# A change to a kernel

A Trainium2 kernel in raw Bass. Each change is traced through the code before it is run; then its result is given, and at the end why.

## The inputs

From the reference program:

~~~python
D_MODEL = 1024
BATCH = 1
SEQ = 512
DEPTH = 1
C_CONV = 512
CONV_WIDTH = 31
RW_HEADS = 8
RW_HEAD_DIM = 64
RW_WIDTH = RW_HEADS * RW_HEAD_DIM
LORA_W = 32
LORA_A = 32
LORA_G = 96
N_BRANCH = 2
PK_HEADS = 8
PK_DIM = 256
PK_HALF = PK_DIM // 2
N_KEYS = 128
N_EXPERTS = N_KEYS * N_KEYS
PK_TOPK = 16
EXPERT_BLOCK = 128
NORM_EPS = 1e-6
LN_EPS = 1e-5
GN_EPS = 64e-5
COL_CONV = 2 * C_CONV
COL_RKV = 3 * RW_WIDTH
COL_LORA = LORA_W + LORA_A + LORA_G
COL_GATE = N_BRANCH * D_MODEL
D_IN = COL_CONV + COL_RKV + COL_LORA + COL_GATE
kernel_name = 'hybrid_conv_rwkv7_peer_block'
_drawn_inputs = setup_inputs
def setup_inputs(seed: int = 0) -> dict:
    key = jax.random.key(seed)
    ks = jax.random.split(key, 40)
    f32 = jnp.float32
    L = DEPTH
    def nrm(k, shape, std):
        return jax.random.normal(k, shape, f32) * std
    def ones_noise(k, shape, base=1.0):
        return base + 0.05 * jax.random.normal(k, shape, f32)
    return {
        'x': jax.random.normal(ks[0], (BATCH, SEQ, D_MODEL), f32),
        'norm_mix_g': ones_noise(ks[1], (L, D_MODEL)),
        'w_in': nrm(ks[2], (L, D_MODEL, D_IN), D_MODEL ** -0.5),
        'conv_dw': nrm(ks[3], (L, CONV_WIDTH, C_CONV), CONV_WIDTH ** -0.5),
        'conv_dw_b': nrm(ks[4], (L, C_CONV), 0.02),
        'conv_ln_g': ones_noise(ks[5], (L, C_CONV)),
        'conv_ln_b': nrm(ks[6], (L, C_CONV), 0.02),
        'conv_pw': nrm(ks[7], (L, C_CONV, D_MODEL), C_CONV ** -0.5),
        'conv_pw_b': nrm(ks[8], (L, D_MODEL), 0.02),
        'rw_mu': jax.random.uniform(ks[9], (L, COL_RKV + COL_LORA), f32),
        'rw_w0': jax.random.uniform(ks[10], (L, RW_WIDTH), f32, -5.0, -1.0),
        'rw_w2': nrm(ks[11], (L, LORA_W, RW_WIDTH), 0.3 * LORA_W ** -0.5),
        'rw_a0': nrm(ks[12], (L, RW_WIDTH), 0.1),
        'rw_a2': nrm(ks[13], (L, LORA_A, RW_WIDTH), LORA_A ** -0.5),
        'rw_g2': nrm(ks[14], (L, LORA_G, RW_WIDTH), LORA_G ** -0.5),
        'rw_k_k': ones_noise(ks[15], (L, RW_WIDTH), 0.85),
        'rw_k_a': ones_noise(ks[16], (L, RW_WIDTH)),
        'rw_r_k': nrm(ks[17], (L, RW_HEADS, RW_HEAD_DIM), 0.1),
        'rw_gn_g': ones_noise(ks[18], (L, RW_WIDTH)),
        'rw_gn_b': nrm(ks[19], (L, RW_WIDTH), 0.02),
        'rw_w_o': nrm(ks[20], (L, RW_WIDTH, D_MODEL), RW_WIDTH ** -0.5),
        'w_out': nrm(ks[21], (L, D_MODEL, D_MODEL), D_MODEL ** -0.5),
        'norm_ffn_g': ones_noise(ks[22], (L, D_MODEL)),
        'peer_wq': nrm(ks[23], (L, D_MODEL, PK_HEADS * PK_DIM), D_MODEL ** -0.5),
        'peer_keys': nrm(ks[24], (L, PK_HEADS, 2, N_KEYS, PK_HALF), PK_HALF ** -0.5),
        'peer_u': nrm(ks[25], (L, N_EXPERTS, D_MODEL), D_MODEL ** -0.5),
        'peer_v': nrm(ks[26], (L, N_EXPERTS, D_MODEL), 0.25),
        'norm_f_g': ones_noise(ks[27], (D_MODEL,)),
    }
def setup_inputs(seed=0):
    import zlib
    import numpy as np
    out = dict(_drawn_inputs(seed))
    spreads = {}
    factors = {'conv_dw_b': 3.136,
     'conv_ln_b': 4.842,
     'conv_pw_b': 3.677,
     'rw_w2': 5.589,
     'rw_a0': 3.529,
     'rw_k_k': 12.095,
     'rw_gn_g': 3.119,
     'rw_gn_b': 15.329,
     'conv_ln_g': 3.101,
     'norm_ffn_g': 3.207}
    for name, (base, spread) in spreads.items():
        noise = np.random.default_rng([zlib.crc32(name.encode()), seed]).standard_normal(out[name].shape)
        drawn = base * np.exp(spread * noise) if base else spread * noise
        out[name] = __import__('jax').numpy.asarray(drawn.astype(out[name].dtype))
    for name, factor in factors.items():
        out[name] = (out[name] * factor).astype(out[name].dtype)
    return out
~~~

## The kernel

This version passes the check below. Parts that the changes do not touch are left out, as marked.

~~~python
from contextlib import ExitStack
import numpy as np
import concourse.bass as bass
from concourse import mybir
F32 = mybir.dt.float32
F32R = mybir.dt.float32r
U32 = mybir.dt.uint32
ALU = mybir.AluOpType
ACT = mybir.ActivationFunctionType
AX = mybir.AxisListType
P = 128
D, T = 1024, 512
DC = D // P
CB = 512 // P
TAPS = 31
HEADS, HD = 8, 64
CHUNK = 64
TT = T // P
LW, LA, LG = 32, 32, 96
PKH, TOPK, NK = 8, 16, 128
NORM_EPS, LN_EPS, GN_EPS = 1e-6, 1e-5, 64e-5
C_ID, C_M1024, C_M512, C_HEAD1, C_HEADM, C_STRICT, C_INCL, C_E1, C_E1T, C_E2, C_E4, C_E8, C_E16, C_E32, \
    C_IOTA = range(15)
NCONST = 15
VEC = [("gmix", DC), ("dw", CB * TAPS), ("dwb", CB), ("lng", CB), ("lnb", CB), ("pwb", DC), ("mu", 12),
       ("mua", 1), ("mub", 1), ("w0", CB), ("a0", CB), ("kk", CB), ("ka", CB), ("rk", CB), ("gng", CB),
       ("gnb", CB), ("gffn", DC), ("gf", DC), ("eps", 3)]
VOFF = {}
# ... lines 29 to 32 left out
NVEC = _o
W_RKV, W_CONV, W_MIX, W_OUT, W_Q = 0, 12, 20, 44, 52
NW = 68
WRAW, WSPL = 4, 2
MIX_ORDER = [("a", 0), ("b", 0), ("a", 1), ("b", 1)]
for _d in range(DC):
    MIX_ORDER += [("p", _d)] + ([("a", _d + 2), ("b", _d + 2)] if _d + 2 < DC else [])
G = 4
PRE = 2
NG = NK // G
T_W = 32
NTB = T // T_W
NPRE = PRE * NG
KB = 1024
def build(nc, xT, consts, reset, vecs, wlora, wall, w2a2, g2, keysT, uT, v_tab, w_dram, g_dram, yT):
    def at(name, kb, shape, dt=F32):
        return nc.alloc_sbuf_tensor_at(name, shape, dt, offset=16512 + int(kb * KB))
# ... lines 50 to 60 left out
    glu = at("glu", 72, [P, CB, TAPS - 1 + T])
    cy = at("cy", 81, [P, CB, T])
# ... lines 63 to 91 left out
    bb = at("bb", 131, [P, CB, P])
    sqh = at("sqh", 133, [P, CB, P])
    pend = at("pend", 202, [P, 2, CB, 2])
    tok = [at(n, 135 + 4 * i, [P, 2, CB * P]) for i, n in enumerate(["v_tok", "be_tok", "ke_tok", "nkt_tok"])]
    v_tok, be_tok, ke_tok, nkt_tok = tok
    lt = at("lt", 151, [P, 2, 4, P])
    nn = at("nn", 155, [P, 2, 4, P])
    xx = at("xx", 159, [P, 2, 4, P])
    mak = at("mak", 163, [P, 2, 4, P])
    nt = at("nt", 167, [P, 2, 2, 4, P])
    mrb = at("mrb", 175, [P, 2, 2, 4, P])
    mrk = at("mrk", 183, [P, 2, 2, 4, P])
    w1t = at("w1t", 191, [P, 2, CB, P])
    mv = at("mv", 195, [P, 2, 512])
    sa = at("sa", 199, [P, 512])
    state = at("state", 203, [P, CB, P])
    sdec = at("sdec", 205, [P, CB, P])
    yt = r_in
    bonus = k_in
    cyH = at("cyH", 125, [P, CB, T], F32R)
    cyL = at("cyL", 133, [P, CB, T], F32R)
    oH = at("oH", 157, [P, CB, T], F32R)
    oL = at("oL", 165, [P, CB, T], F32R)
    mixH = at("mixH", 173, [P, DC, T], F32R)
    mixL = at("mixL", 44, [P, DC, T], F32R)
    sga = at("sga", 60, [P, 2, T])
# ... lines 118 to 163 left out
    def C(i):
        return cst[:, i, :]
    def vc(name, i=0, n=1, rows=P):
        o = VOFF[name] + i
        return vec[0:rows, o:o + n]
    def bc1(a, n):
        return a.unsqueeze(2).broadcast_to([P, a.shape[1], n, a.shape[2]])
    def bc2(a, n):
        return a.unsqueeze(3).broadcast_to([P, a.shape[1], a.shape[2], n])
    def bc(col, n):
        return col.unsqueeze(2).broadcast_to([P, col.shape[1], n])
    with ExitStack() as ctx:
        def sem(name):
            return ctx.enter_context(nc.semaphore(name))
        bank = [ctx.enter_context(nc.psum_tensor(f"bank{i}", [P, 512], F32)) for i in range(8)]
# ... lines 179 to 182 left out
        s_cst, s_x, s_lora, s_small, s_keys = (sem(n) for n in
                                               ["cst_loaded", "x_loaded", "lora_loaded", "small_loaded",
                                                "keys_loaded"])
# ... lines 186 to 188 left out
        dve_order, act_order, pool_order = sem("dve_order"), sem("act_order"), sem("pool_order")
        h_split = sem("h_split")
        sq_ready, sq_used = sem("sq_ready"), sem("sq_used")
        zero_ready = sem("zero_ready")
        shift_ready, rkv_ready = sem("shift_ready"), sem("rkv_ready")
        lora_shifted, lora_ready = sem("lora_shifted"), sem("lora_ready")
        conv_out, cy_sq = sem("conv_out"), sem("cy_sq")
# ... lines 196 to 201 left out
        hl_again, ysq_ready, o_ready, h_again = (sem(n) for n in ["hl_again", "ysq_ready", "o_ready", "h_again"])
        mix_ready, xr_loaded = sem("mix_ready"), sem("xr_loaded")
# ... lines 204 to 219 left out
        def wait_filled(eng, name):
            eng.wait_ge(filled[turn[name][0]], turn[name][1])
        def wait_taken(eng, name):
            eng.wait_ge(taken[turn[name][0]], turn[name][2])
        def fill_sem(name):
            return filled[turn[name][0]]
        def take_sem(name):
            return taken[turn[name][0]]
        def ps(name):
            return bank[turn[name][0]]
        @block.tensor
        def _(pe):
            def begin(name, b):
                if takes[b]:
                    pe.wait_ge(taken[b], takes[b])
                fills[b] += 1
                takes[b] += 1
                turn[name] = (b, fills[b], takes[b])
                return bank[b]
            def mm(out, lhsT, rhs, start=True, stop=True):
                return pe.matmul(out, lhsT, rhs, start=start, stop=stop, skip_group_check=True)
            def mm3(out, lH, lL, rH, rL, first, last):
                mm(out, lH, rH, first, False)
                mm(out, lH, rL, False, False)
                return mm(out, lL, rH, False, last)
            def project(name, b, n, xH, xL):
                o = begin(name, b)
                pe.wait_ge(wl_ready, n + 1)
                for c in range(DC):
                    last = mm3(o[:, :], wH[:, n % WSPL, c, :], wL[:, n % WSPL, c, :], xH[:, c, :], xL[:, c, :],
                               c == 0, c == DC - 1)
                last.then_inc(fill_sem(name), 1)
            def mean_square(name, b, sqt, nth):
                o = begin(name, b)
                fills[b] -= 1
                for c in range(DC):
                    pe.wait_ge(sq_ready, nth * DC + c + 1)
                    mm(o[:, :], C(C_M1024), sqt[:, c % 2, :], c == 0, c == DC - 1).then_inc(sq_used, 1)
# ... lines 258 to 286 left out
            def tile_bank():
                ring[0] += 1
                return ring[0] % 5
            def low_rank(t):
                ts_ = slice(t * P, (t + 1) * P)
                for name, r0, r1 in (("zw", 0, LW), ("za", LW, LW + LA)):
                    o = begin(f"{name}{t}", tile_bank())
                    for i in range(CB):
                        last = mm(o[:, i * P:(i + 1) * P], w2a2_s[r0:r1, i * P:(i + 1) * P], lwa[r0:r1, ts_])
                    last.then_inc(fill_sem(f"{name}{t}"), 1)
            def head_sum(name, s, t):
                o = begin(f"{name}{t}", tile_bank())
                pe.wait_ge(s, t + 1)
                mm(o[:, :], C(C_HEAD1), sqh[:, :, :].rearrange("p a b -> p (a b)")).then_inc(
                    fill_sem(f"{name}{t}"), 1)
            def token_major(t):
                pe.wait_ge(feats_ready, t + 1)
                for name, src in (("nkt", nkt[:, t % 2]), ("v", v_in[:, :, t * P:(t + 1) * P]),
                                  ("be", be[:, t % 2]), ("ke", ke[:, t % 2])):
                    o = begin(f"{name}T{t}", tile_bank())
                    for i in range(CB):
                        last = pe.transpose(o[:, i * P:(i + 1) * P], src[:, i, :], C(C_ID))
                    last.then_inc(fill_sem(f"{name}T{t}"), 1)
            def products(t):
                pe.wait_ge(feats_ready, t + 1)
                f = {"n": nkt, "b": bh, "k": kh, "r": rt}
                for name, l, r in (("M", "n", "b"), ("MT", "b", "n"), ("ak", "k", "n"), ("rb", "b", "r"),
                                   ("rq", "k", "r")):
                    for par in range(2):
                        rows = slice(HD * par, HD * par + HD)
                        o = begin(f"{name}{par}_{t}", tile_bank())
                        for i in range(CB):
                            last = mm(o[:, i * P:(i + 1) * P], f[l][rows, t % 2, i, :], f[r][rows, t % 2, i, :])
                        last.then_inc(fill_sem(f"{name}{par}_{t}"), 1)
            def invert(t):
                for lv in range(5):
                    for par in range(2):
                        o = begin(f"X{lv}{par}_{t}", tile_bank())
                        wait_taken(pe, f"MT{par}_{t}")
                        wait_taken(pe, f"M{par}_{t}" if lv == 0 else f"N{lv - 1}{par}_{t}")
                        for i in range(4):
                            last = mm(o[:, i * P:(i + 1) * P], lt[:, par, i, :], nn[:, par, i, :])
# ... lines 329 to 342 left out
            def solved(t):
                o = begin(f"W1{t}", tile_bank())
                wait_taken(pe, f"nktT{t}")
                for par in range(2):
                    wait_taken(pe, f"NT4{par}_{t}")
                    for i in range(CB):
                        c = (2 * i + par) * HD
                        last = mm(o[HD * par:HD * par + HD, i * P:(i + 1) * P], nkt_tok[:, t % 2, c:c + HD],
                                  nt[:, t % 2, par, i, :])
                last.then_inc(fill_sem(f"W1{t}"), 1)
                o = begin(f"MV{t}", tile_bank())
                wait_taken(pe, f"vT{t}")
                for par in range(2):
                    wait_taken(pe, f"ak{par}_{t}")
                    for i in range(CB):
                        c = (2 * i + par) * HD
                        last = mm(o[:, c:c + HD], mak[:, par, i, :], v_tok[:, t % 2, c:c + HD])
                last.then_inc(fill_sem(f"MV{t}"), 1)
            def chunk(c):
                t, rows = c // 2, slice(CHUNK * (c % 2), CHUNK * (c % 2) + CHUNK)
                o = begin(f"SA{c}", 5)
                wait_taken(pe, f"MV{t}")
                wait_taken(pe, f"W1{t}")
                for par in range(2):
                    for i in range(CB):
                        q = (2 * i + par) * HD
                        mm(o[rows, q:q + HD], nt[:, t % 2, par, i, rows], mv[:, t % 2, q:q + HD],
                           par == 0 and i == 0, False)
                if c:
                    wait_taken(pe, f"ST{c - 1}")
                else:
                    pe.wait_ge(state_ready, 1)
                for i in range(CB):
                    last = mm(o[rows, i * P:(i + 1) * P], w1t[:, t % 2, i, rows], state[:, i, :], False, i == CB - 1)
                last.then_inc(fill_sem(f"SA{c}"), 1)
                st = begin(f"ST{c}", 6)
                wait_taken(pe, f"keT{t}")
                for i in range(CB):
                    q = slice(i * P, (i + 1) * P)
                    mm(st[:, q], ke_tok[rows, t % 2, q], v_tok[rows, t % 2, q], i == 0, False)
                y = begin(f"Y{c}", 7)
                for i in range(CB):
                    mm(y[:, i * CHUNK:(i + 1) * CHUNK], state[:, i, :], rt[:, t % 2, i, rows], i == 0, False)
                wait_taken(pe, f"beT{t}")
                wait_taken(pe, f"SA{c}")
                for i in range(CB):
# ... lines 389 to 434 left out
            for i in range(CB):
                o = begin(f"gmean{i}", 0)
                mm(o[:, :], C(C_HEADM), yt[:, i, :]).then_inc(filled[0], 1)
                if i in (1, 3):
                    mix_block(2 + i // 2)
                o = begin(f"gvar{i}", 1)
                pe.wait_ge(ysq_ready, i + 1)
                mm(o[:, :], C(C_HEADM), gsq[:, :]).then_inc(filled[1], 1)
                o = begin(f"gate{i}", 2)
                mm(o[:, :], g2_s[:, i * P:(i + 1) * P], lgs[:, :]).then_inc(filled[2], 1)
            pe.wait_ge(o_ready, CB)
            pe.wait_ge(cy_ready, CB)
# ... lines 447 to 454 left out
            def key_scores(m):
                o = begin(f"sc{m}", 1 + m % 2)
                wait_taken(pe, f"q{m}")
                for t in range(TT):
                    last = mm(o[:, t * P:(t + 1) * P], qt[:, m % 2, t * P:(t + 1) * P], keys[:, m, :])
                last.then_inc(fill_sem(f"sc{m}"), 1)
# ... lines 461 to 465 left out
            def scores(n, s, quarter=None):
                if not quarter:
                    pe.wait_ge(ul_ready, n + 1)
                    pe.wait_ge(gelu_ready, n + 1)
                for c in range(DC) if quarter is None else (2 * quarter, 2 * quarter + 1):
                    last = mm3(bank[4 + s][:, :], uH[:, s, c, :], uL[:, s, c, :], h2H[:, c, :], h2L[:, c, :],
                               c == 0, c == DC - 1)
                if c == DC - 1:
                    last.then_inc(scores_done, 1)
# ... lines 475 to 514 left out
            def group(q, par, more):
                for sweep in range(2):
                    for g in range(G):
                        unit(q, par, G * sweep + g)
                    if more:
                        scores(NPRE + 2 * (q + 1) + sweep, sweep)
# ... lines 521 to 544 left out
            def load_u(row, slot):
                src = uT[row] if isinstance(row, int) else uT[bass.ds(row, 1)].rearrange("o p c n -> p (o c) n")
                sp.dma_start(uraw[:, slot, :, :], src).then_inc(u_loaded[slot], 16)
            def pre_row(i, j):
                return 2 * G * i + G * (j // 2) + j % 2
            def load_v(q, u):
                g, half = u % G, u // G
                sp.dma_start(vraw[:, half, g, :], v_tab[bass.ds((G * q + g) * P, P), half * 512:(half + 1) * 512]
                             ).then_inc(v_loaded[u], 16)
            def load_wg(q, par):
                sp.dma_start(wg[:, par], w_dram[:, :, bass.ds(q * G, G), :].rearrange("b p e t -> p b e t")
                             ).then_inc(wg_loaded[par], 16)
                sp.dma_start(gl[:, par], g_dram[bass.ds(q * PRE, PRE)].rearrange("n p t -> p n t")
                             ).then_inc(wg_loaded[par], 16)
            def store_g(n, s):
                sp.wait_ge(gelu_ready, n + 3)
                dst = g_dram[n] if isinstance(n, int) else g_dram[bass.ds(n, 1)].rearrange("n p t -> p (n t)")
                sp.dma_start(dst, ge[:, s, :]).then_inc(g_stored[s], 16)
# ... lines 563 to 573 left out
            def beside_w(i, last):
                for j in range(4):
                    n = NPRE // 2 + 4 * i + j
                    sp.wait_ge(ul_ready, n + 1)
                    load_u(G * (j // 2) + PRE + j % 2 if last else pre_row(NPRE // 8 + i + 1, j), j)
                    if j % 2:
                        sp.wait_ge(wst_ready, 2 + 16 * i + 8 * (j // 2) + 8)
                        b = j // 2
                        sp.dma_start(w_dram[bass.ds(2 * i + b, 1)].rearrange("b p e t -> p (b e) t"),
                                     wst[:, b, :, :]).then_inc(wst_stored[b], 16)
                    store_g(n, j % 2)
# ... lines 585 to 592 left out
            def group_loads(q, par, more):
                for s in range(2):
                    if more:
                        sp.wait_ge(ul_ready, NPRE + 2 * q + s + 1)
                        load_u(G * (q + 2) + PRE + s, 2 * par + s)
                    for u in range(4 * s, 4 * s + 4):
                        sp.wait_ge(vl_ready, 2 * G * q + u + 1)
                        load_v(q + 1, u)
                    if s == 0 and more:
                        sp.wait_ge(act_ready, G * q + G)
                        load_wg(q + 2, par)
# ... lines 604 to 613 left out
        def _(act):
            def fn(out, in_, f, **kw):
                return act.activation(out, in_, f, **kw)
            def root(out, name, k):
                return fn(out, ps(name)[:, :], ACT.Sqrt, bias=vc("eps", k))
            def wjob(n):
                if n < W_MIX:
                    return f"w{n}"
                if n < W_OUT:
                    kind, d = MIX_ORDER[n - W_MIX]
                    return {"a": "ga", "b": "gb", "p": "wo"}[kind] + str(d)
                return f"wout{n - W_OUT}" if n < W_Q else f"q{n - W_Q}"
            def split_h(n):
                if n >= NW:
                    return
                act.wait_ge(w_loaded[n % WRAW], 16 * (n // WRAW + 1))
                if n >= WSPL:
                    wait_filled(act, wjob(n - WSPL))
                fn(wH[:, n % WSPL, :, :], wraw[:, n % WRAW, :, :], ACT.Copy).then_inc(wh_ready, 1)
# ... lines 633 to 654 left out
            for n in range(12):
# ... lines 656 to 658 left out
                else:
                    act.wait_ge(lora_shifted, 2)
                fn(shift[:, n % 2, 1:], ps(f"w{n}")[:, :], ACT.Copy).then_inc(take_sem(f"w{n}"), 1)
                split_h(n + 2)
            for i in range(CB):
                n = W_CONV + 2 * i
                wait_filled(act, f"w{n}")
                if i:
                    wait_taken(act, f"w{n - 1}")
                fn(sgb[:, :], ps(f"w{n}")[:, :], ACT.Sigmoid).then_inc(take_sem(f"w{n}"), 1)
                if n + 3 < W_MIX:
                    split_h(n + 2)
                    split_h(n + 3)
            def conv_squares():
                for i in range(CB):
                    if i < CB - 1:
                        act.wait_ge(cy_norm, i + 1)
                    else:
                        wait_taken(act, "cmean")
                    fn(glu[:, i, 0:T], cy[:, i, :], ACT.Square).then_inc(cy_sq, 1)
            def decay_and_a(t):
                for name, dst, col in (("zw", ld, "w0"), ("za", aa, "a0")):
                    wait_filled(act, f"{name}{t}")
                    if t:
                        act.wait_ge(feats_ready, t)
                    for i in range(CB):
                        last = fn(dst[:, i, :], ps(f"{name}{t}")[:, i * P:(i + 1) * P], ACT.Sigmoid,
                                  bias=vc(col, i))
                    last.then_inc(take_sem(f"{name}{t}"), 1)
            def kk_squares(t):
                act.wait_ge(kn_ready, t + 1)
                if t:
                    wait_filled(act, f"rk{t - 1}")
                fn(sqh[:, :, :], kn[:, :, :], ACT.Square).then_inc(sqk_ready, 1)
            def root_and_exps(t):
                wait_taken(act, f"kn{t}")
                fn(be[:, t % 2], be[:, t % 2], ACT.Sqrt).then_inc(kn_root, 1)
                act.wait_ge(cum_ready, t + 1)
                fn(em[:, :, :], bb[:, :, :], ACT.Exp, scale=-1.0)
                fn(ep[:, :, :], bb[:, :, :], ACT.Exp)
                fn(ex[:, :, :], ex[:, :, :], ACT.Exp).then_inc(exps_ready, 1)
            def token_copies(t):
                for name, dst in (("nkt", nkt_tok), ("v", v_tok), ("be", be_tok), ("ke", ke_tok)):
                    wait_filled(act, f"{name}T{t}")
                    if t >= 2:
                        wait_filled(act, f"Y{2 * t - 3}")
                    fn(dst[:, t % 2, :], ps(f"{name}T{t}")[:, :], ACT.Copy).then_inc(take_sem(f"{name}T{t}"), 1)
            def chunk_copies(c):
                rows = slice(CHUNK * (c % 2), CHUNK * (c % 2) + CHUNK)
                wait_filled(act, f"SA{c}")
                if c:
                    wait_filled(act, f"Y{c - 1}")
                fn(sa[rows, :], ps(f"SA{c}")[rows, :], ACT.Copy).then_inc(take_sem(f"SA{c}"), 1)
                wait_filled(act, f"Y{c}")
                fn(yt[:, :, c * CHUNK:(c + 1) * CHUNK],
                   ps(f"Y{c}")[:, 0:CB * CHUNK].rearrange("p (a b) -> p a b", b=CHUNK), ACT.Copy).then_inc(
                       take_sem(f"Y{c}"), 1)
            decay_and_a(0)
            kk_squares(0)
            root_and_exps(0)
            token_copies(0)
            for t in range(TT):
                more = t + 1 < TT
                if more:
                    decay_and_a(t + 1)
                wait_filled(act, f"W1{t}")
                if t >= 2:
                    wait_filled(act, f"Y{2 * t - 3}")
                fn(w1t[:, t % 2, :, :], ps(f"W1{t}")[:, :].rearrange("p (a b) -> p a b", b=P), ACT.Copy).then_inc(
                    take_sem(f"W1{t}"), 1)
                wait_filled(act, f"MV{t}")
                fn(mv[:, t % 2, :], ps(f"MV{t}")[:, :], ACT.Copy).then_inc(take_sem(f"MV{t}"), 1)
                if more:
                    kk_squares(t + 1)
                chunk_copies(2 * t)
                if more:
                    root_and_exps(t + 1)
                chunk_copies(2 * t + 1)
                if more:
                    token_copies(t + 1)
            split_h(W_MIX)
            split_h(W_MIX + 1)
            for c in range(DC):
                fn(hH[:, c, :], h[:, c, :], ACT.Copy).then_inc(h_again, 1)
            conv_squares()
            def gate(k):
                kind, d = MIX_ORDER[k]
                name = f"g{kind}{d}"
                wait_filled(act, name)
                if d >= 2:
                    act.wait_ge(mix_ready, 2 * (d - 1))
                fn((sga if kind == "a" else sgw)[:, d % 2, :], ps(name)[:, :], ACT.Sigmoid).then_inc(
                    take_sem(name), 1)
                split_h(W_MIX + k + 2)
# ... lines 753 to 765 left out
            for i in range(CB):
                act.wait_ge(cy_norm, CB - 1 + i + 1)
                fn(glu[:, i, 0:T], cy[:, i, :], ACT.Sigmoid).then_inc(cy_sig, 1)
            for k in range(4, len(MIX_ORDER)):
                if MIX_ORDER[k][0] == "p":
# ... lines 771 to 784 left out
            for m in range(2 * PKH):
                wait_filled(act, f"q{m}")
                if m >= 2:
                    wait_filled(act, f"sc{m - 2}")
                fn(qt[:, m % 2, :], ps(f"q{m}")[:, :], ACT.Copy).then_inc(take_sem(f"q{m}"), 1)
                split_h(W_Q + m + 2)
            def u_high(n, lap, slot):
                act.wait_ge(u_loaded[slot], 16 * lap + 16)
                if not (isinstance(n, int) and n < 2):
                    act.wait_ge(scores_done, n - 1)
                fn(uH[:, slot % 2, :, :], uraw[:, slot, :, :], ACT.Copy).then_inc(uh_ready, 1)
            def gelu(n, s):
                act.wait_ge(scores_done, n + 1)
                fn(ge[:, s, :], bank[4 + s][:, :], ACT.Gelu).then_inc(gelu_ready, 1)
            def ahead(n0, i, j):
                u_high(n0 + 4 * i + j + 1, n0 // 4 + i + (j + 1) // 4, (j + 1) % 4)
# ... lines 801 to 822 left out
            def w_batches(i, j):
                for b in range(4):
                    act.wait_ge(wmm_done, 4 + 16 * i + 4 * j + b + 1)
                    o = 4 * (4 * (j % 2) + b)
                    fn(wst[:, j // 2, :, o:o + 4].rearrange("p e t -> p t e"),
                       bank[6 + b % 2][:, :].rearrange("p (t e) -> p t e", t=4), ACT.Copy).then_inc(wst_ready, 1)
            def beside_w(i, first):
                for j in range(4):
                    if not first and j % 2 == 0:
                        act.wait_ge(wst_stored[j // 2], 16 * i)
                    w_batches(i, j)
                    ahead(NPRE // 2, i, j + 1)
                    act.wait_ge(g_stored[j % 2], 16 * (NPRE // 4 + 2 * i + j // 2))
                    gelu(NPRE // 2 + 4 * i + j, j % 2)
# ... lines 837 to 840 left out
            def a_high(q, par, g):
                act.wait_ge(act_ready, G * q + g + 1)
                fn(aH[:, par * G + g, :], af[:, g % 2, :], ACT.Copy).then_inc(ah_ready, 1)
            def v_high(q, u):
                act.wait_ge(v_loaded[u], 16 * q + 16)
                if not (isinstance(q, int) and q == 0 and u < 4):
                    prev_q, pu = (q, u - 4) if u >= 4 else (q - 1, u + 4)
                    if pu % G == G - 1:
                        act.wait_ge(sweep_done, 8 * prev_q + 4 * (pu // G) + 4)
                    else:
                        act.wait_ge(unit_done, 6 * prev_q + 3 * (pu // G) + pu % G + 1)
                fn(vH[:, u % 4, :], vraw[:, u // G, u % G, :], ACT.Copy).then_inc(vh_ready, 1)
            def own_gelu(q, s):
                if isinstance(q, int) and q == 0:
                    act.wait_ge(g_stored[s], 16 * NPRE // 2)
                else:
                    act.wait_ge(act_ready, G * (q - 1) + PRE + s + 1)
                gelu(NPRE + 2 * q + s, s)
# ... lines 859 to 893 left out
        def _(dve):
            count = [0]
            def tick(ins):
                count[0] += 1
                ins.then_inc(dve_order, 1)
            def after():
                dve.wait_ge(dve_order, count[0])
            tt, tsc, stt = dve.tensor_tensor, dve.tensor_scalar, dve.scalar_tensor_tensor
            def split_l(n):
                if n >= NW:
                    return
                dve.wait_ge(wh_ready, n + 1)
                tt(wL[:, n % WSPL, :, :], wraw[:, n % WRAW, :, :], wH[:, n % WSPL, :, :], ALU.subtract).then_inc(
                    wl_ready, 1)
            tick(dve.memset(shift[:, :, 0:1], 0.0))
            dve.memset(glu[:, :, 0:TAPS - 1], 0.0).then_inc(zero_ready, 1)
            dve.wait_ge(s_cst, 48)
            tick(tsc(omka[:, :], vc("ka", 0, CB), -1.0, 1.0, ALU.mult, ALU.add))
            dve.wait_ge(s_x, 16)
# ... lines 913 to 927 left out
            after()
            stt(sgb[0:64, :], sdiff[0:64, :], vc("mua", 0, 1, 64), shift[0:64, 0, 1:], ALU.mult, ALU.add).then_inc(
                lora_shifted, 1)
            dve.wait_ge(lora_shifted, 1)
# ... lines 932 to 935 left out
            after()
            stt(sgb[0:LG, :], sdiff[0:LG, :], vc("mub", 0, 1, LG), shift[0:LG, 1, 1:], ALU.mult, ALU.add).then_inc(
                lora_shifted, 1)
            for n in range(12):
# ... lines 940 to 942 left out
                after()
                stt(dst[:, n % 4, :], sdiff[:, :], vc("mu", n), shift[:, n % 2, 1:], ALU.mult, ALU.add).then_inc(
                    rkv_ready, 1)
                dve.wait_ge(rkv_ready, n + 1)
                split_l(n + 2)
            dve.wait_ge(zero_ready, 1)
            for i in range(CB):
                n = W_CONV + 2 * i
                wait_taken(dve, f"w{n}")
                wait_filled(dve, f"w{n + 1}")
                tt(glu[:, i, TAPS - 1:], ps(f"w{n + 1}")[:, :], sgb[:, :], ALU.mult).then_inc(take_sem(f"w{n + 1}"), 1)
                if n + 3 < W_MIX:
                    split_l(n + 2)
                    split_l(n + 3)
            wait_taken(dve, f"w{W_MIX - 1}")
            done_taps, last_tap = [0], [0]
            def taps(k):
                for _ in range(k):
                    if done_taps[0] == CB * TAPS:
                        return
                    i, j = divmod(done_taps[0], TAPS)
                    done_taps[0] += 1
                    if j == 0:
                        ins = tsc(cy[:, i, :], glu[:, i, 0:T], vc("dw", i * TAPS), vc("dwb", i), ALU.mult, ALU.add)
                    else:
                        dve.wait_ge(dve_order, last_tap[0])
                        ins = stt(cy[:, i, :], glu[:, i, j:j + T], vc("dw", i * TAPS + j), cy[:, i, :],
                                  ALU.mult, ALU.add)
                    if j < TAPS - 1:
                        tick(ins)
                        last_tap[0] = count[0]
                    else:
                        ins.then_inc(conv_out, 1)
            dve.memset(state[:, :, :], 0.0).then_inc(state_ready, 1)
            def flat(a):
                return a.rearrange("p a b -> p (a b)")
            def masked(name, dst, mask, par):
                wait_filled(dve, name)
                m = C(mask).unsqueeze(1).broadcast_to([P, 4, P])
                tt(dst, ps(name)[:, :].rearrange("p (a b) -> p a b", b=P), m, ALU.mult).then_inc(take_sem(name), 1)
            def decays(t):
                tsl, s = slice(t * P, (t + 1) * P), t % 2
                wait_taken(dve, f"zw{t}")
                tick(tsc(flat(ld[:, :, :]), flat(ld[:, :, :]), -float(np.exp(-0.5)), None, ALU.mult))
                after()
# ... lines 988 to 991 left out
                tt(flat(ex[:, :, :]), flat(bb[:, :, :]), flat(ld[:, :, :]), ALU.subtract).then_inc(cum_ready, 1)
                tt(kn[:, :, :], k_in[:, :, tsl], bc(vc("kk", 0, CB), P), ALU.mult).then_inc(kn_ready, 1)
                wait_taken(dve, f"za{t}")
                for i in range(CB):
# ... lines 996 to 999 left out
                wait_filled(dve, f"kn{t}")
                tsc(flat(be[:, s]), ps(f"kn{t}")[:, :], 1e-24, None, ALU.max).then_inc(take_sem(f"kn{t}"), 1)
                after()
            def keys_and_rates(t):
                tsl, s = slice(t * P, (t + 1) * P), t % 2
                for i in range(CB):
                    ins = stt(sqh[:, i, :], r_in[:, i, tsl], vc("rk", i), k2[:, i, :], ALU.mult, ALU.mult)
                ins.then_inc(rk_ready, 1)
                dve.wait_ge(kn_root, t + 1)
                tick(dve.reciprocal(flat(be[:, s]), flat(be[:, s])))
# ... lines 1010 to 1017 left out
            def scaled(t):
                tsl, s = slice(t * P, (t + 1) * P), t % 2
                tick(tt(kh[:, s], k2[:, :, :], em[:, :, :], ALU.mult))
                tick(dve.tensor_copy(pend[:, s], ep[:, :, CHUNK - 1::CHUNK]))
                after()
                tick(tt(bh[:, s], bb[:, :, :], em[:, :, :], ALU.mult))
                wait_filled(dve, f"rk{t}")
                tt(bonus[:, :, tsl], ps(f"rk{t}")[:, :].rearrange("p (a b) -> p a b", b=P), v_in[:, :, tsl],
                   ALU.mult).then_inc(take_sem(f"rk{t}"), 1)
                after()
                for src, dst in ((bh, be), (kh, ke)):
                    for i in range(CB):
                        pe_ = pend[:, s, i, :].unsqueeze(2).broadcast_to([P, 2, CHUNK])
                        ins = tt(dst[:, s, i, :].rearrange("p (c n) -> p c n", n=CHUNK),
                                 src[:, s, i, :].rearrange("p (c n) -> p c n", n=CHUNK), pe_, ALU.mult)
                ins.then_inc(feats_ready, 1)
            def masks_and_inverse(t):
                s = t % 2
                ident4 = C(C_ID).unsqueeze(1).broadcast_to([P, 4, P])
                for par in range(2):
                    name = f"M{par}_{t}"
                    wait_filled(dve, name)
                    tick(tt(xx[:, par], ps(name)[:, :].rearrange("p (a b) -> p a b", b=P),
                            C(C_E1).unsqueeze(1).broadcast_to([P, 4, P]), ALU.mult))
                    after()
                    tt(nn[:, par], xx[:, par], ident4, ALU.add).then_inc(take_sem(name), 1)
                    taps(1)
                for par in range(2):
                    name = f"MT{par}_{t}"
                    wait_filled(dve, name)
                    tick(tt(lt[:, par], ps(name)[:, :].rearrange("p (a b) -> p a b", b=P),
                            C(C_STRICT).unsqueeze(1).broadcast_to([P, 4, P]), ALU.mult))
                    after()
                    tick(tt(nt[:, s, par], lt[:, par], C(C_E1T).unsqueeze(1).broadcast_to([P, 4, P]), ALU.mult))
                    after()
                    tt(nt[:, s, par], nt[:, s, par], ident4, ALU.add).then_inc(take_sem(name), 1)
                    taps(1)
                for name, dst, mask in (("ak", mak, C_STRICT), ("rb", mrb, C_INCL), ("rq", mrk, C_INCL)):
                    for par in range(2):
                        masked(f"{name}{par}_{t}", dst[:, par] if dst is mak else dst[:, s, par], mask, par)
                        taps(1)
                for lv in range(5):
                    for par in range(2):
                        masked(f"X{lv}{par}_{t}", xx[:, par], (C_E2, C_E4, C_E8, C_E16, C_E32)[lv], par)
                        taps(1)
                    for par in range(2):
                        for name, dst in ((f"N{lv}{par}_{t}", nn[:, par]), (f"NT{lv}{par}_{t}", nt[:, s, par])):
                            if name not in turn:
                                continue
                            wait_filled(dve, name)
                            wait_filled(dve, f"NT{lv}{par}_{t}")
                            tt(dst, ps(name)[:, :].rearrange("p (a b) -> p a b", b=P), dst, ALU.add).then_inc(
                                take_sem(name), 1)
                        taps(1)
            def new_state(c):
                s = (c // 2) % 2
                if c:
                    wait_taken(dve, f"ST{c - 1}")
                else:
                    dve.wait_ge(state_ready, 1)
                tick(tt(sdec[:, :, :], state[:, :, :], bc(pend[:, s, :, c % 2], P), ALU.mult))
                after()
                wait_filled(dve, f"ST{c}")
                wait_filled(dve, f"SA{c}")
                wait_filled(dve, f"Y{c}")
                for par in range(2):
                    rows = slice(HD * par, HD * par + HD)
                    ins = tt(state[rows, :, rows],
                             ps(f"ST{c}")[rows, :].rearrange("p (a b) -> p a b", b=P)[:, :, rows],
                             sdec[rows, :, rows], ALU.add)
                ins.then_inc(take_sem(f"ST{c}"), 1)
            decays(0)
            keys_and_rates(0)
            scaled(0)
            for t in range(TT):
                masks_and_inverse(t)
                if t + 1 < TT:
                    decays(t + 1)
                new_state(2 * t)
                if t + 1 < TT:
                    keys_and_rates(t + 1)
                new_state(2 * t + 1)
                if t + 1 < TT:
                    scaled(t + 1)
            taps(CB * TAPS)
            for c in range(DC):
                dve.wait_ge(h_again, c + 1)
                tt(hL[:, c, :], h[:, c, :], hH[:, c, :], ALU.subtract).then_inc(hl_again, 1)
            split_l(W_MIX)
            split_l(W_MIX + 1)
            dve.wait_ge(conv_out, CB)
            wait_filled(dve, "cmean")
            for i in range(CB):
                tt(cy[:, i, :], cy[:, i, :], ps("cmean")[:, :], ALU.subtract).then_inc(
                    cy_norm if i < CB - 1 else take_sem("cmean"), 1)
            wait_taken(dve, "cmean")
            split_l(W_MIX + 2)
# ... lines 1115 to 1118 left out
            for i in range(CB):
                tick(tt(cy[:, i, :], cy[:, i, :], rs[:, :], ALU.mult))
                after()
                tsc(cy[:, i, :], cy[:, i, :], vc("lng", i), vc("lnb", i), ALU.mult, ALU.add).then_inc(cy_norm, 1)
            for i in range(CB):
                wait_filled(dve, f"gmean{i}")
                tt(yt[:, i, :], yt[:, i, :], ps(f"gmean{i}")[:, :], ALU.subtract).then_inc(take_sem(f"gmean{i}"), 1)
                if i in (1, 3):
                    split_l(W_MIX + 4 + i // 2)
# ... lines 1128 to 1136 left out
                wait_filled(dve, f"gate{i}")
                tt(yt[:, i, :], yt[:, i, :], ps(f"gate{i}")[:, :], ALU.mult).then_inc(take_sem(f"gate{i}"), 1)
                wait_taken(dve, f"gate{i}")
                tick(dve.tensor_copy(oH[:, i, :], yt[:, i, :]))
                after()
                tt(oL[:, i, :], yt[:, i, :], oH[:, i, :], ALU.subtract).then_inc(o_ready, 1)
            for i in range(CB):
# ... lines 1144 to 1147 left out
                after()
                tt(cyL[:, i, :], cy[:, i, :], cyH[:, i, :], ALU.subtract).then_inc(cy_ready, 1)
            dve.wait_ge(o_ready, CB)
            for k in range(4, len(MIX_ORDER)):
# ... lines 1152 to 1156 left out
                wait_filled(dve, f"pw{d}")
                stt(ma[:, :], ps(f"pw{d}")[:, :], vc("pwb", d), sga[:, d % 2, :], ALU.add, ALU.mult).then_inc(
                    take_sem(f"pw{d}"), 1)
                wait_taken(dve, f"gb{d}")
                wait_filled(dve, f"wo{d}")
                tt(mb[:, :], ps(f"wo{d}")[:, :], sgw[:, d % 2, :], ALU.mult).then_inc(take_sem(f"wo{d}"), 1)
                wait_taken(dve, f"pw{d}")
                wait_taken(dve, f"wo{d}")
# ... lines 1165 to 1185 left out
            for m in range(2 * PKH):
# ... lines 1187 to 1189 left out
                S = [ps(f"sc{m}")[:, t * P:(t + 1) * P] for t in range(TT)]
# ... lines 1191 to 1254 left out
            def u_low(n, slot):
                dve.wait_ge(uh_ready, n + 1)
                tt(uL[:, slot % 2, :, :], uraw[:, slot, :, :], uH[:, slot % 2, :, :], ALU.subtract).then_inc(
                    ul_ready, 1)
# ... lines 1259 to 1270 left out
            def weigh(q, lap, par, g):
                if g == 0:
                    dve.wait_ge(wg_loaded[par], 32 * lap + 32)
                if g >= PRE:
                    dve.wait_ge(gelu_ready, NPRE + 2 * q + g - PRE + 3)
                if not (isinstance(q, int) and q == 0 and g < 2):
                    dve.wait_ge(al_ready, G * q + g - 1)
                src = gl[:, par, g, :] if g < PRE else ge[:, g - PRE, :]
                tt(af[:, g % 2, :].rearrange("p (b t) -> p b t", t=T_W), src.rearrange("p (b t) -> p b t", t=T_W),
                   wg[:, par, :, g, :], ALU.mult).then_inc(act_ready, 1)
            def a_low(q, par, g):
                dve.wait_ge(ah_ready, G * q + g + 1)
                tt(aL[:, par * G + g, :], af[:, g % 2, :], aH[:, par * G + g, :], ALU.subtract).then_inc(al_ready, 1)
            def v_low(q, u):
                dve.wait_ge(vh_ready, 2 * G * q + u + 1)
                tt(vL[:, u % 4, :], vraw[:, u // G, u % G, :], vH[:, u % 4, :], ALU.subtract).then_inc(vl_ready, 1)
            def add_up(q, sweep):
                for j in range(4):
                    dve.wait_ge(sweep_done, 8 * q + 4 * sweep + j + 1)
                    dst = x1[:, 4 * sweep + j, :]
                    tt(dst, bank[j][:, :], dst, ALU.add).then_inc(acc_added, 1)
            dve.sem_inc(acc_added, 4)
            u_low(NPRE + 1, 1)
# ... lines 1294 to 1329 left out
            step(NG // 2 - 1, 0, True)
            step(NG // 2 - 1, 1, False)
            dve.wait_ge(acc_added, 4 + 8 * NG)
            wait_taken(dve, "ms3")
            tick(dve.reciprocal(rs3[:, :], rs3[:, :]))
            after()
            for c in range(DC):
                if c >= 2:
                    dve.wait_ge(y_stored[c % 2], 16 * (c // 2))
                stt(yo[:, c % 2, :], x1[:, c, :], vc("gf", c), rs3[:, :], ALU.mult, ALU.mult).then_inc(y_ready, 1)
        @block.gpsimd
        def _(pool):
            pool.wait_ge(hl_again, DC)
            pool.dma_start(x1[:, :, :], xT).then_inc(xr_loaded, 16)
            wait_taken(pool, f"wout{DC - 1}")
            pool.dma_start(keys[:, :, :], keysT).then_inc(s_keys, 16)
            def u_low(n, slot):
                pool.wait_ge(uh_ready, n + 1)
                pool.tensor_tensor(uL[:, slot % 2, :, :], uraw[:, slot, :, :], uH[:, slot % 2, :, :],
                                   ALU.subtract).then_inc(ul_ready, 1)
            u_low(0, 0)
            with pool.Fori(0, NPRE // 8) as i:
                for j in range(4):
                    u_low(4 * i + j + 1, (j + 1) % 4)
            for t in range(TT):
                wait_taken(pool, f"e2T{t}")
            with pool.Fori(0, NPRE // 8) as i:
                pool.tensor_copy(e2s[:, :], et[:, 1, bass.ds(2 * T_W * i, 2 * T_W)]).then_inc(pool_order, 1)
                pool.wait_ge(pool_order, i + 1)
                for j in range(4):
                    for b in range(4):
                        pool.wait_ge(wmm_done, 16 * i + 4 * j + b + 1)
                        pool.sem_inc(batch_begun, 1)
                        for k in range(3):
                            tok = 16 * j + 4 * b + k
                            ins = pool.tensor_scalar(oh2[:, b, k, :], C(C_IOTA), e2s[:, tok:tok + 1], None,
                                                     ALU.is_equal)
                        ins.then_inc(oh2_ready, 1)
                pool.wait_ge(oh2_ready, 16 * i + 16)
def constants():
    i, j = np.arange(P)[:, None], np.arange(P)[None, :]
# ... lines 1371 to 1383 left out
def columns(v):
    return np.asarray(v).reshape(-1, P).T
def kernel(x, norm_mix_g, w_in, conv_dw, conv_dw_b, conv_ln_g, conv_ln_b, conv_pw, conv_pw_b,
# ... lines 1387 to 1390 left out
    def pad(v):
        return np.pad(np.asarray(v), (0, P - len(v)))[:, None]
    def blocks(w):
        w = np.asarray(w)
        return w.reshape(w.shape[0] // P, P, w.shape[1] // P, P).transpose(2, 1, 0, 3)
# ... lines 1396 to 1408 left out
    dw = np.asarray(conv_dw)[0].reshape(TAPS, CB, P).transpose(2, 1, 0).reshape(P, CB * TAPS)
# ... lines 1410 to 1431 left out
    for name, a in arrays.items():
        arrays[name] = a = np.ascontiguousarray(a)
        args[name] = nc.dram_tensor(name, a.shape, mybir.dt.from_np(a.dtype), kind="ExternalInput").ap()
    args["w_dram"] = nc.dram_tensor("w_dram", (NTB, P, NK, T_W), F32, kind="Internal").ap()
    args["g_dram"] = nc.dram_tensor("g_dram", (NPRE, P, T), F32, kind="Internal").ap()
    args["yT"] = nc.dram_tensor("yT", (DC, P, T), F32, kind="ExternalOutput").ap()
# ... lines 1438 to 1441 left out
~~~

## The check

Each version is built for the chip and then run in the instruction-level simulator with its race detector on. The run must end, and the outputs must be finite and agree with the reference within bounds. A version can fail by a data race, a semaphore race, a deadlock, NaN or inf, wrong values, a read of memory that it has not written, or a refusal by the build. The simulator fills memory that was never written with NaN and refuses most reads of bytes that still belong to an earlier tile.

## Change 1, to the kernel above

~~~diff
--- before.py
+++ after.py
@@ -101,8 +101,9 @@
     nt = at("nt", 167, [P, 2, 2, 4, P])
     mrb = at("mrb", 175, [P, 2, 2, 4, P])
     mrk = at("mrk", 183, [P, 2, 2, 4, P])
-    w1t = at("w1t", 191, [P, 2, CB, P])
-    mv = at("mv", 195, [P, 2, 512])
+    w1t = at("w1t", 191, [P, CB, P])
+    mv = at("mv", 193, [P, 512])
+    tapped = at("tapped", 195, [P, 2, T])
     sa = at("sa", 199, [P, 512])
     state = at("state", 203, [P, CB, P])
     sdec = at("sdec", 205, [P, CB, P])
@@ -366,14 +367,14 @@
                 for par in range(2):
                     for i in range(CB):
                         q = (2 * i + par) * HD
-                        mm(o[rows, q:q + HD], nt[:, t % 2, par, i, rows], mv[:, t % 2, q:q + HD],
+                        mm(o[rows, q:q + HD], nt[:, t % 2, par, i, rows], mv[:, q:q + HD],
                            par == 0 and i == 0, False)
                 if c:
                     wait_taken(pe, f"ST{c - 1}")
                 else:
                     pe.wait_ge(state_ready, 1)
                 for i in range(CB):
-                    last = mm(o[rows, i * P:(i + 1) * P], w1t[:, t % 2, i, rows], state[:, i, :], False, i == CB - 1)
+                    last = mm(o[rows, i * P:(i + 1) * P], w1t[:, i, rows], state[:, i, :], False, i == CB - 1)
                 last.then_inc(fill_sem(f"SA{c}"), 1)
                 st = begin(f"ST{c}", 6)
                 wait_taken(pe, f"keT{t}")
@@ -722,12 +723,12 @@
                 if more:
                     decay_and_a(t + 1)
                 wait_filled(act, f"W1{t}")
-                if t >= 2:
-                    wait_filled(act, f"Y{2 * t - 3}")
-                fn(w1t[:, t % 2, :, :], ps(f"W1{t}")[:, :].rearrange("p (a b) -> p a b", b=P), ACT.Copy).then_inc(
+                if t:
+                    wait_filled(act, f"Y{2 * t - 1}")
+                fn(w1t[:, :, :], ps(f"W1{t}")[:, :].rearrange("p (a b) -> p a b", b=P), ACT.Copy).then_inc(
                     take_sem(f"W1{t}"), 1)
                 wait_filled(act, f"MV{t}")
-                fn(mv[:, t % 2, :], ps(f"MV{t}")[:, :], ACT.Copy).then_inc(take_sem(f"MV{t}"), 1)
+                fn(mv[:, :], ps(f"MV{t}")[:, :], ACT.Copy).then_inc(take_sem(f"MV{t}"), 1)
                 if more:
                     kk_squares(t + 1)
                 chunk_copies(2 * t)
@@ -955,24 +956,6 @@
                     split_l(n + 2)
                     split_l(n + 3)
             wait_taken(dve, f"w{W_MIX - 1}")
-            done_taps, last_tap = [0], [0]
-            def taps(k):
-                for _ in range(k):
-                    if done_taps[0] == CB * TAPS:
-                        return
-                    i, j = divmod(done_taps[0], TAPS)
-                    done_taps[0] += 1
-                    if j == 0:
-                        ins = tsc(cy[:, i, :], glu[:, i, 0:T], vc("dw", i * TAPS), vc("dwb", i), ALU.mult, ALU.add)
-                    else:
-                        dve.wait_ge(dve_order, last_tap[0])
-                        ins = stt(cy[:, i, :], glu[:, i, j:j + T], vc("dw", i * TAPS + j), cy[:, i, :],
-                                  ALU.mult, ALU.add)
-                    if j < TAPS - 1:
-                        tick(ins)
-                        last_tap[0] = count[0]
-                    else:
-                        ins.then_inc(conv_out, 1)
             dve.memset(state[:, :, :], 0.0).then_inc(state_ready, 1)
             def flat(a):
                 return a.rearrange("p a b -> p (a b)")
@@ -1041,7 +1024,6 @@
                             C(C_E1).unsqueeze(1).broadcast_to([P, 4, P]), ALU.mult))
                     after()
                     tt(nn[:, par], xx[:, par], ident4, ALU.add).then_inc(take_sem(name), 1)
-                    taps(1)
                 for par in range(2):
                     name = f"MT{par}_{t}"
                     wait_filled(dve, name)
@@ -1051,15 +1033,12 @@
                     tick(tt(nt[:, s, par], lt[:, par], C(C_E1T).unsqueeze(1).broadcast_to([P, 4, P]), ALU.mult))
                     after()
                     tt(nt[:, s, par], nt[:, s, par], ident4, ALU.add).then_inc(take_sem(name), 1)
-                    taps(1)
                 for name, dst, mask in (("ak", mak, C_STRICT), ("rb", mrb, C_INCL), ("rq", mrk, C_INCL)):
                     for par in range(2):
                         masked(f"{name}{par}_{t}", dst[:, par] if dst is mak else dst[:, s, par], mask, par)
-                        taps(1)
                 for lv in range(5):
                     for par in range(2):
                         masked(f"X{lv}{par}_{t}", xx[:, par], (C_E2, C_E4, C_E8, C_E16, C_E32)[lv], par)
-                        taps(1)
                     for par in range(2):
                         for name, dst in ((f"N{lv}{par}_{t}", nn[:, par]), (f"NT{lv}{par}_{t}", nt[:, s, par])):
                             if name not in turn:
@@ -1068,7 +1047,6 @@
                             wait_filled(dve, f"NT{lv}{par}_{t}")
                             tt(dst, ps(name)[:, :].rearrange("p (a b) -> p a b", b=P), dst, ALU.add).then_inc(
                                 take_sem(name), 1)
-                        taps(1)
             def new_state(c):
                 s = (c // 2) % 2
                 if c:
@@ -1099,7 +1077,6 @@
                 new_state(2 * t + 1)
                 if t + 1 < TT:
                     scaled(t + 1)
-            taps(CB * TAPS)
             for c in range(DC):
                 dve.wait_ge(h_again, c + 1)
                 tt(hL[:, c, :], h[:, c, :], hH[:, c, :], ALU.subtract).then_inc(hl_again, 1)
@@ -1339,7 +1316,23 @@
                 stt(yo[:, c % 2, :], x1[:, c, :], vc("gf", c), rs3[:, :], ALU.mult, ALU.mult).then_inc(y_ready, 1)
         @block.gpsimd
         def _(pool):
+            pool.wait_ge(s_cst, 48)
+            pool.wait_ge(zero_ready, 1)
+            steps = 0
+            for i in range(CB):
+                wait_taken(pool, f"w{W_CONV + 2 * i + 1}")
+                for j in range(TAPS):
+                    dst = cy[:, i, :] if j == 0 else tapped[:, j % 2, :]
+                    pool.tensor_scalar(dst, glu[:, i, j:j + T], vc("dw", i * TAPS + j), vc("dwb", i) if j == 0 else None,
+                                       ALU.mult, *([ALU.add] if j == 0 else [])).then_inc(pool_order, 1)
+                    steps += 1
+                    if j:
+                        pool.wait_ge(pool_order, steps)
+                        ins = pool.tensor_tensor(cy[:, i, :], cy[:, i, :], tapped[:, j % 2, :], ALU.add)
+                        ins.then_inc(pool_order if j < TAPS - 1 else conv_out, 1)
+                        steps += j < TAPS - 1
             pool.wait_ge(hl_again, DC)
+            pool.wait_ge(conv_out, CB)
             pool.dma_start(x1[:, :, :], xT).then_inc(xr_loaded, 16)
             wait_taken(pool, f"wout{DC - 1}")
             pool.dma_start(keys[:, :, :], keysT).then_inc(s_keys, 16)
@@ -1355,7 +1348,7 @@
                 wait_taken(pool, f"e2T{t}")
             with pool.Fori(0, NPRE // 8) as i:
                 pool.tensor_copy(e2s[:, :], et[:, 1, bass.ds(2 * T_W * i, 2 * T_W)]).then_inc(pool_order, 1)
-                pool.wait_ge(pool_order, i + 1)
+                pool.wait_ge(pool_order, i + steps + 1)
                 for j in range(4):
                     for b in range(4):
                         pool.wait_ge(wmm_done, 16 * i + 4 * j + b + 1)
~~~

### Trace

1. The diff, hunk by hunk.
 - Allocation: `w1t` becomes [P, CB, P] at 191, `mv` becomes [P, 512] at 193, and a new `tapped` [P, 2, T] sits at 195.
 - `chunk`: `mv` and `w1t` lose the `t % 2` index.
 - ACT scan loop: the guard changes from Y{2t-3} for t >= 2 to Y{2t-1} for t >= 1.
 - DVE: `taps`, its calls and the final `taps(CB * TAPS)` go.
 - GpSimd: 124 `tensor_scalar` and 120 `tensor_tensor` instructions are added. They read `glu`, write `tapped` and `cy`, and raise `pool_order` and `conv_out`.
 - GpSimd: `pool.wait_ge(conv_out, CB)` is added before the x1 load, and the e2s wait becomes `i + steps + 1`.

2. Bytes between the printed neighbours. `w1t` is 4*128*4 = 2048 bytes, 191 to 193. `mv` is 2048 bytes, 193 to 195. `tapped` is 2*512*4 = 4096 bytes, 195 to 199, and `sa` starts at 199. The scan's own tensors do not overlap.

3. Does a single-buffered `w1t`/`mv` lose data? Its readers are the SA matmuls of chunks 2t and 2t+1. For t=1 ACT waits for Y1. PE issues SA1 before Y1, and the Trainium skill (the TensorE page) says matmuls complete in program order, so Y1 filled means SA1 has read both tensors. The same holds at t=3 with Y5. The wait also covers `mv`, written next on ACT. The new content is guarded by `wait_taken(pe, f"MV{t}")` and `wait_taken(pe, f"W1{t}")`.

4. Could the stronger wait deadlock? At t=1 ACT has already run `chunk_copies(1)`, which contains `wait_filled(act, f"Y{c}")` with c=1. The new wait is met on arrival, so it blocks nothing new.

5. Pool operands: `glu`, `cy`, `tapped` and `vec` are fp32 SBUF tensors, so no PSUM operand reaches GpSimd. `vc("dw", ...)` is a [P, 1] scalar, a form the passing code already gives the pool with `e2s[:, tok:tok + 1]`. `s_cst` at 48 is the same wait that DVE uses before reading `vec`.

6. Is `glu` ready? The pool waits `zero_ready` for the left 30 columns and `wait_taken(pool, f"w{W_CONV + 2 * i + 1}")`. That semaphore is raised by `tt(glu[:, i, TAPS - 1:], ...)` itself, for the same i. The tap j=30 reads columns 30 to 541, inside 542. This closes.

7. Count `pool_order`. With i=0: j=0 gives 1. At j=1 the product gives 2, there is a wait for 2, and the sum gives 3. At j=2 the product gives 4 and a wait for 4 covers the first sum. At j=30 the product gives 60 and the sum goes to `conv_out`. So there are 60 steps per block and 240 in all. The later wait at i=0 is for 241, which is exactly 240 plus the tensor_copy, and the last at i=7 is for 248.

8. WAR on `tapped`: j=3 writes slot 1, last read by the j=1 sum, which the wait at j=2 covers. Across blocks, the j=30 sum of block 0 reads slot 0 and raises only `conv_out`, while block 1's j=2 product writes slot 0. Before that product the pool has waited for block 1's j=1 product. That product is issued after the j=30 sum, works on the same partitions and so the same cores. The passing code leans on the same fact, as only the last of three `oh2` writes raises `oh2_ready`. No fault is found here.

9. Consumers of `cy`: DVE waits `conv_out` at CB before `tt(cy[:, i, :], cy[:, i, :], ps("cmean"), ...)`. ACT's squares overwrite `glu` only after `cy_norm` or cmean taken, both later. `conv_out` still totals 4. conv_stats is left out. The arithmetic is the same product and sum.

10. The lifetime of bytes 195 to 199 now changes. `mv` was touched only in the scan, after `wait_taken(dve, f"w{W_MIX - 1}")`, thus after w19. `tapped` is written once w13 is taken, while PE still has w14 to w19 to project. Its last write can come after the scan, since nothing in the scan waits for the pool. Is anything else live in 195 to 199 then?

11. The allocations of `hH`, `hL`, `wraw`, `wH`, `wL`, `x1` and `h` are in lines left out, so only packing can speak. ACT rewrites `hH` and DVE rewrites `hL` after the scan (`h_again`, `hl_again`), which means that both were overlaid by scan tensors. Each is a whole split copy of `h`, [P, 8, 512] in 4 bytes, so 16 KiB.

12. Both must stay intact during the gate projections, beside `cyH` 125-133, `cyL` 133-141, `oH` 157-165, `oL` 165-173, `mixH` 173-189, `mixL` 44-60, `sga` from 60, `glu` from 72 and `cy` 81-89. The usable end is (229376-16512)/1024 = 207.9. Gaps of 16 KiB or more are 0-44, 89-125, 141-157 and 189-207.9.

13. Range 0-44 may carry constants (7.5), vectors (0.8), `wraw` 16, `wH` 8 and `wL` 8, about 40. Range 89-125 would have to hold `r_in`, `k_in` and `v_in` (24 during the projections), leaving 12. The two split copies then fit only at 141-157 and in 189-207.9. A 16 KiB tensor there covers 195-199 wherever it starts. If the weights sit there instead, they too are live during w14 to w19. Only `x1` there would be harmless, and then a split copy has no evident home. This is inference from sizes, not a printed address.

14. Follow it. The pool passes `wait_taken` for w13 and writes `tapped[:, 1, :]` at j=1. PE at that time issues w14 or later, reading `xH[:, c, :]` and `xL[:, c, :]` for every c. No semaphore goes from PE's w19 to the pool before block i=3. So the write and the reads are unordered, and the reads would return conv products.

15. At the far end: after `chunk_copies(7)` ACT runs `fn(hH[:, c, :], h[:, c, :], ACT.Copy)`, and DVE follows with `hL`. Neither waits for `conv_out`; DVE reaches that wait only after both `split_l` calls. The removed `taps(CB * TAPS)` had ended before the `hL` loop. The skill's GPSIMD page puts a two-input fp32 instruction at about 2.6 cycles per element, near 1.1 µs for 512, so 120 sums alone take over 130 µs. An overlap there is plausible too.

16. `cy` is also written earlier than before, from w13 instead of w19. No printed tensor shares 81-89. The x1 load waits for both `hl_again` and `conv_out`, so it comes after all of the pool's taps, whichever bytes it covers.

17. Weighing. The semaphore counts, `w1t`/`mv` reuse and pool chain hold. The exposed access is the write of `tapped` at 195-199 during w14 to w19 and again beside the re-split of `h`, with no ordering edge. The packing points to a split copy of `h` on those bytes. A data race is forecast; wrong values would be its consequence, met later. The doubt is that the addresses are left out.

Verdict before the run: it fails with a data race (chance of passing: 33 in 100).

### Result

The version passed the check.

## Why change 1 passed

A near version failed with a data race:

~~~text
RaceCondition: Single-core race (core 0)
WRITE(x1_64) without proper synchronization with prior op READ(tapped_107) which is Pool instruction #249, but this WRITE is only synchronized with Pool instructions through #248. The current op is SDMA packets on SWDGE queue 0 (qPoolDynamic) engines 0,1,2,3,4,5,6,7,8,9,10,11,12,13,14,15 (#0 on engine 0).
Prior Instruction I-10538 :  PL TensorTensor wait:S[pool_order]>=240 out=[dt.float32@cy_61_set+1536:[[2048, 128], [1, 512]]] in=[dt.float32@cy_61_set+1536:[[2048, 128], [1, 512]], dt.float32@tapped_107_set:[[1024, 128], [1, 512]]] op=AluOpType.add  update:S[conv_out]++1
[cut]
~~~

From that version to this one:

~~~diff
--- before.py
+++ after.py
@@ -1333,4 +1333,5 @@
                         steps += j < TAPS - 1
             pool.wait_ge(hl_again, DC)
+            pool.wait_ge(conv_out, CB)
             pool.dma_start(x1[:, :, :], xT).then_inc(xr_loaded, 16)
             wait_taken(pool, f"wout{DC - 1}")
~~~

The place most easily broken is the handover of bytes 195 to 199 from `tapped` to `x1`. The near version's message gives the overlap: `WRITE(x1_64)` against `READ(tapped_107)`.

The reader is I-10538, a Pool TensorTensor that waits `pool_order` >= 240, reads `cy` at +1536 (block 3) and slot 0 of `tapped`, and raises `conv_out`. That is the j=30 sum of the last block. It never raises `pool_order`, so the awaited value 240 covers only its product, which agrees with "only synchronized with Pool instructions through #248".

The write is SDMA traffic on the SWDGE queue. By the message, issue from the pool's own queue after the sum does not order it. `pool.wait_ge(hl_again, DC)` counts DVE's work and says nothing about the sum. The added `pool.wait_ge(conv_out, CB)` needs all four final sums, so `x1` is written after the last read of `tapped`.

Other risks close in printed lines. `wait_filled(act, f"Y{2 * t - 1}")` protects single `w1t` and `mv`, because matmuls complete in program order (the TensorE page). The `pool_order` total of 240 makes `i + steps + 1` exact, and `wait_taken(pool, ...)` orders each `glu` block. The pass settles nothing about the chip.

The trace in hindsight. Step 13 went wrong: "The two split copies then fit only at 141-157 and in 189-207.9". It assumed that 89-125 "would have to hold `r_in`, `k_in` and `v_in`". Step 12 counted 44-60 as taken by `mixL` and left out 64-72. During the projections `mixL` and `sga` are not yet live, so 44 to 72, below `glu`, is 28 KiB and can hold those 24 KiB. Both split copies (32 KiB) then fit in the 36 KiB of 89-125. Where they really sit is not printed.

Step 14 treated the inferred address as evidence of a race, and step 15 leaned on it too.

Step 13 did allow that `x1` there would be harmless, and step 16 found its load guarded by both waits. The load's wait on `hl_again`, which follows the scan, already suggested `x1` over scan bytes. Step 16 passed in a clause over the wait that decided the case. The counts in steps 2 and 7 are right: 240 is also in the message.

To carry over. When compute on the pool is followed by a pool DMA into bytes it may have used, check that the DMA's waits cover the last pool instruction that used those bytes, not only one before it, or that an explicit drain stands between them. A packing argument about unprinted addresses must redo the live ranges for each phase before it supports a race.
